# A change to a kernel

A Trainium2 kernel in raw Bass. Each change is traced through the code before it is run; then its result is given, and at the end why.

## The inputs

From the reference program:

~~~python
D_MODEL = 1024
BATCH = 1
SEQ = 1024
DEPTH = 1
DEC_BATCH = 8
DEC_SEQ = 1
PAST_LEN = 4096
PAGE_SIZE = 128
D_MIX = D_MODEL
NSA_WIDTH = D_MIX // 2
SSM_WIDTH = D_MIX - NSA_WIDTH
HEAD_DIM = 64
N_HEADS = NSA_WIDTH // HEAD_DIM
N_KV = 2
GQA = N_HEADS // N_KV
KV_WIDTH = N_KV * HEAD_DIM
N_BRANCH = 3
CMP_BLOCK = 32
SEL_BLOCK = 64
CMP_PER_SEL = SEL_BLOCK // CMP_BLOCK
N_SEL = 16
WINDOW = 512
WIN_QBLOCK = 128
SEL_QCHUNK = 32
SSM_GROUP = 16
N_SSM_GROUPS = SSM_WIDTH // SSM_GROUP
SSM_STATE = 64
N_BUCKETS = 32
MAX_DISTANCE = 128
N_MEM = 256
MEM_HEADS = 4
MEM_HEAD_DIM = 128
MEM_WIDTH = MEM_HEADS * MEM_HEAD_DIM
D_FF = -(-(8 * D_MODEL) // (3 * 256)) * 256
EPS = 1e-6
NEG = -1e30
TINY = 1e-30
FORCE = 1e4
SCALE = HEAD_DIM ** -0.5
MEM_SCALE = MEM_HEAD_DIM ** -0.5
OFF_KVC = NSA_WIDTH
OFF_KVS = OFF_KVC + 2 * KV_WIDTH
OFF_KVW = OFF_KVS + 2 * KV_WIDTH
OFF_GATE = OFF_KVW + 2 * KV_WIDTH
OFF_U = OFF_GATE + N_HEADS * N_BRANCH
IN_COLS = OFF_U + SSM_WIDTH
~~~

The reference program's inputs, by name, type and shape:

~~~text
x_prompt: float32 [1, 1024, 1024]
x_sample: float32 [8, 1, 1024]
cache_kv_cmp: float32 [1, 320, 128, 2, 2, 64]
cache_kv_sel: float32 [1, 320, 128, 2, 2, 64]
cache_kv_win: float32 [1, 8, 512, 2, 2, 64]
state_ssm_re: float32 [1, 8, 32, 64]
state_ssm_im: float32 [1, 8, 32, 64]
cache_mem_kv: float32 [1, 8, 256, 2, 4, 128]
page_table: int32 [8, 32]
mem_prompt: float32 [1, 256, 1024]
w_in: float32 [1, 1024, 1816]
w_out: float32 [1, 1024, 1024]
norm_g: float32 [1, 6, 1024]
grp_norm_g: float32 [1, 1024]
cmp_pos: float32 [1, 2, 32, 64]
cmp_proj: float32 [1, 2, 64, 64]
rel_bias: float32 [32, 8]
ssm_a_re: float32 [1, 32, 64]
ssm_a_im: float32 [1, 32, 64]
ssm_b_re: float32 [1, 32, 64, 16]
ssm_b_im: float32 [1, 32, 64, 16]
ssm_c_re: float32 [1, 32, 16, 64]
ssm_c_im: float32 [1, 32, 16, 64]
ssm_d: float32 [1, 512]
ssm_log_dt: float32 [1, 32]
glu_w: float32 [1, 512, 512]
glu_b: float32 [1, 512]
mem_norm_g: float32 [1, 1024]
xq: float32 [1, 1024, 512]
xkv: float32 [1, 1024, 1024]
xo: float32 [1, 512, 1024]
ffn_wi: float32 [1, 1024, 5632]
ffn_wo: float32 [1, 2816, 1024]
~~~

## The kernel

This version passes the check below. Parts that the changes do not touch are left out, as marked.

~~~python
from contextlib import ExitStack
from math import log, pi
import numpy as np
import concourse.bass as bass
from concourse import mybir
F32 = mybir.dt.float32
F32R = mybir.dt.float32r
I32 = mybir.dt.int32
U32 = mybir.dt.uint32
ALU = mybir.AluOpType
ACT = mybir.ActivationFunctionType
X = mybir.AxisListType.X
P = 128
D = 1024
KD = D // P
T = 1024
NT = T // P
DB = 8
TC = T + DB
CH = TC // 3
HD = 64
NH = 8
NKV = 2
GQ = NH // NKV
KVC = 3 * 2 * NKV * HD
NG = 3 * NH
OFF_U = NH * HD + KVC + NG
CB = 32
WIN = 512
PAST = 4096
PAGE = 128
NPAGE = PAST // PAGE
NSB = PAST // 64
PICK = 13
SLOTS = PICK + 2
PARAM_DMAS = 9
ROWS = 8
LINES = 64 // ROWS
SL = SLOTS * LINES
SK = SL + 1
GAT0 = [11, 11, 10]
NPAIR = 16
L4 = 4
NC = T // L4
NF = 22
DFF = NF * P
FG = 3
NGRP = -(-NF // FG)
FFN_ITEMS = 2 * NF + 4 * NGRP
XH = 4
NM = 256
EPS = 1e-6
TINY = 1e-30
SC = HD ** -0.5
NEG = -1e30 / SC
FLOOR = -1e20 / SC
XSC = P ** -0.5
QS = 4
AHEAD = 2
NPM = AHEAD + 1
VL = T + P - 1
def bucket_ranges():
    n = np.arange(T)
    big = 16 + (np.log(np.maximum(n, 16).astype(np.float32) / 16) / log(8) * 16).astype(np.int32)
    b = np.where(n < 16, n, np.minimum(big, 31))
    return [(int(v), int(np.argmax(b == v)), int(T - 1 - np.argmax(b[::-1] == v))) for v in np.unique(b)]
def token_tile(i):
    return (i * P, P) if i < NT else (T, DB)
def attention_units():
    out = []
    for i in range(NT):
        out.append((i, 0, 0, 0, 4 * (i + 1)))
        for h in range(NH):
            out.append((i, h, 1, 0, P * (i + 1)))
            k0 = max(0, i - 4) * P
            out.append((i, h, 2, k0, P * (i + 1) - k0))
    return out
SUMS_AT = 2
BETWEEN = {SUMS_AT + 3 * 4 * DB + 1 + 2 * b: [("sT", b), ("sP", b)] for b in range(DB)}
BETWEEN.update({122: ["sc"], 124: ["sps", "scT"], 127: ["sov", "ix1"], 130: ["ix2"]})
def ffn_items():
    items = []
    for grp in range(NGRP):
        for k in group_tiles(grp):
            items += [("g", k), ("u", k)]
        items += [("o", grp, m) for m in range(0, 8, 2)]
    return items
def group_tiles(grp):
    return range(grp * FG, min(NF, (grp + 1) * FG))
GLU_AFTER = {4: 2, 9: 3}
KV_AT = {4: 1, 8: 2, 13: 3, 18: 5, 22: 6, 26: 7}
def unit_number(i, h, br):
    return i * (2 * NH + 1) + (2 * h + br if br else 0)
def residual_plan(n):
    order = []
    for i in range(NT + 3):
        if i <= NT:
            order.append((f"b{n}", i))
        if i >= 2:
            order.append((f"f{n}", i - 2))
    return order
def psum_plan():
    order = ["par"] + [("n1", i) for i in range(NT + 1)] + ["C", "h0"]
    order += [("in", m, c) for m in range(4, 8) for c in range(2)]
    order += [("SA", 0)]
    for j in range(NPAIR):
        order += ([("SA", j + 1)] if j + 1 < NPAIR else []) + [("SB", j)]
# ... lines 108 to 113 left out
    order += ["ys", "st"] + [("sst", q) for q in range(4)]
    n = len(attention_units())
    for a in range(n + AHEAD + 1):
        if a < n:
            order.append(("SC", a))
        if AHEAD <= a < n + AHEAD:
            order.append(("TR", a - AHEAD))
        if a > AHEAD:
            order.append(("PV", a - AHEAD - 1))
        order += BETWEEN.get(a, [])
    order += [("glu", m, c) for m in range(2) for c in range(2)]
    order += [("mn", i) for i in range(2)] + [("mk", c) for c in range(8)]
# ... lines 126 to 149 left out
    order += [("b3", i) for i in range(NT + 1)]
    return {k: n for n, k in enumerate(order)}
def hymba_step(nc, x_prompt, x_sample, cache_kv_cmp, cache_kv_sel, cache_kv_win, state_ssm_re, state_ssm_im,
               cache_mem_kv, page_table, mem_prompt, w_in, w_out, norm_g, grp_norm_g, cmp_pos, cmp_proj,
# ... lines 154 to 157 left out
    U = psum_plan()
    AT = attention_units()
    ctx = ExitStack()
    with ctx:
        def sb(name, shape, dt=F32):
            return ctx.enter_context(nc.sbuf_tensor(name, shape, dt))
        def sem(name):
            return ctx.enter_context(nc.semaphore(name))
        ident = sb("ident", [P, P])
        flip = sb("flip", [P, P])
        ones = sb("ones", [P, P])
        same = sb("same", [64, 64])
# ... lines 170 to 180 left out
        csum = sb("csum", [P, 2, 32])
        pblk = sb("pblk", [P, 2, P])
        osT = sb("osT", [P, 3, 64])
        V64 = sb("V64", [64, WIN + 1])
        uS = sb("uS", [P, 4, DB])
        apow = sb("apow", [P, 6, 2, NPAIR])
        line = sb("line", [SL, 64], U32)
        pline = sb("pline", [P, 4, DB], U32)
# ... lines 189 to 197 left out
        A = sb("A", [P, 49504])
        def at(first, *shape):
            n = int(np.prod(shape))
            v = A[:, first:first + n]
            if len(shape) == 2:
                v = v.rearrange("p (a b) -> p a b", b=shape[1])
            elif len(shape) == 3:
                v = v.rearrange("p (a b c) -> p a b c", b=shape[1], c=shape[2])
            elif len(shape) == 4:
                v = v.rearrange("p (a b c d) -> p a b c d", b=shape[1], c=shape[2], d=shape[3])
            return v
        def exact(name, first, *shape, dt=F32R):
            v = nc.alloc_sbuf_tensor_at(name, [P, int(np.prod(shape))], dt, offset=arena_at + 4 * first)[:, :]
            if len(shape) == 2:
                v = v.rearrange("p (a b) -> p a b", b=shape[1])
            return v
        qT = at(26720, 4, TC)
        vkeep = at(8224, NT, 2 * P)
        kTd = exact("kTd", 14368, 2 * NKV, T, dt=F32)
        kH = exact("kH", 33056, 2 * NKV, T)
        kL = exact("kL", 14368, 2 * NKV, T)
        qS = exact("qS", 43296, QS, P)
        U2 = at(10272, NPAIR, NC)
        summ = at(0, DB, 2 * P)
        kcTs = at(2048, DB, P)
        vcs = at(3072, DB, P)
        hT = at(18464, KD, TC)
        wkv = at(26720, KD, KVC + NG)
        gring = [at(30848, ROWS * 256), at(4128, ROWS * 256), at(6176, ROWS * 256)]
        NS = 4
        wring = at(33056, NS, KD, P)
        xin = at(0, NT + 1, D)
        junk = at(10272, D)
        uTm = at(29792, 2, TC)
        kvst = at(47488, 2, KVC + NG)
        posP = at(43872, 256)
        cprod = at(44128, 2, 256)
        prow = at(44896, P)
        drow = at(45024, P)
        dtrow = at(49376, P)
        kvS = kvst[:, NT % 2, 0:KVC]
        H = at(0, NC + 1, 2, NPAIR)
        CP = at(37152, 2, NPAIR, 5, 32)
        Tm = [at(42272, P), at(43296, P)]
        Wm = [at(42400, 2, P), at(43424, 2, P)]
        sTm = [at(4128, 2, P), at(4384, 2, P)]
        posB = at(43872, ROWS, P)
        WT = at(44896, 2, NPAIR, P)
        bb = at(26720, 2, NPAIR, 16)
        braw = at(26720 + 512, 2, NPAIR, 16)
        cc = at(26720 + 1024, 2, NPAIR, 16)
        q = at(26720 + 1536, 4, NPAIR, 16)
        craw = at(26720 + 2560, 8, HD)
        h0row = at(14368, 2, 2048)
        V8 = at(46000, VL)
        prm = at(47200, 16, NPAIR)
        st_rows = at(49280, P)
        sst_rows = at(0, 4 * D)
        r1 = at(44896, 16, 2, 2 * NPAIR)
        turn = A[:, 46400:46400 + 17 * 64].rearrange("p (n a b j) -> p n a b j", n=17, a=2, b=2)
        apw = at(44896 + 1024, 15, 2, NPAIR)
        us3 = at(42656, NPAIR, DB)
        h0T = at(42784, 2, NPAIR, DB)
        hs = at(43040, 2, NPAIR, DB)
        yF = at(44896, 4, TC)
        SQ = at(37152, 4, TC)
        RS = at(41280, TC)
        oF = at(0, 4, TC)
        junkR = at(26720, D)
        dtmp = at(26720 + D, 2, D)
        scr = at(42400, 512)
        junk2 = at(28768, D)
        BT = at(18464, NH, T)
        far = at(37152, NH, P)
        Pm = at(38176, NPM, T)
        PT = at(41248, 2, T)
# ... lines 274 to 334 left out
        PS = ctx.enter_context(nc.psum_tensor("PS", [P, 8, 512], F32))
        def slot(key):
            s = U[key] % 4
            return PS[:, 2 * s:2 * s + 2, :].rearrange("p a b -> p (a b)")
        def chunked(key):
            s = U[key] % 4
            return PS[:, 2 * s:2 * s + 2, 0:CH]
        bias_dram = nc.dram_tensor("bias_by_distance", [NH, VL], F32, kind="Internal").ap()
        win_row = nc.dram_tensor("new_window_row", [DB, 256], F32, kind="Internal").ap()
        sel_row = nc.dram_tensor("new_selected_row", [DB, 256], F32, kind="Internal").ap()
        filled = sem("filled")
# ... lines 346 to 438 left out
        def full(eng, key):
            eng.wait_ge(filled, U[key] + 1)
        def read_out(eng, key):
            eng.wait_ge(emptied[U[key] % 4], U[key] // 4 + 1)
        def free(ins, key):
            ins.then_inc(emptied[U[key] % 4], 1)
        class Own:
            def __init__(self, eng, s):
                self.eng, self.sem, self.n = eng, s, 0
            def step(self, ins):
                ins.then_inc(self.sem, 1)
                self.n += 1
            def settle(self):
                self.eng.wait_ge(self.sem, self.n)
            def then(self, ins):
                self.step(ins)
                self.settle()
# ... lines 456 to 487 left out
        NWO = 8
        def parts_at(n):
            return (wHm[n % 2], wLm[n % 2]) if n < NWO else (wH[n % 2], wL[n % 2])
        def last_unit(item):
            return ("wf", item[1], item[2] + 1, 1) if item[0] == "o" else item + (1,)
        def group_size(item):
            return len(group_tiles(item[1])) * 2 * P if item[0] == "o" else KD * P
        block = ctx.enter_context(nc.Block())
        @block.sync
        def _(sp):
# ... lines 498 to 501 left out
            def state_parameters():
                with nc.allow_non_contiguous_dma(reason="rows of 16 numbers"):
                    for part, src in enumerate((ssm_b_re, ssm_b_im)):
                        sp.dma_start(braw[:, part], src[0].rearrange("(j a) p i -> (a p) j i", a=2)).then_inc(b_in, 16)
                for part, src in enumerate((ssm_c_re, ssm_c_im)):
                    sp.dma_start(craw[:, 4 * part:4 * part + 4],
                                 src[0].rearrange("(q g) i p -> (g i) q p", g=8)).then_inc(c_in, 16)
                for part, src in enumerate((state_ssm_re, state_ssm_im)):
                    sp.dma_start(h0row[0:DB, part], src[0].rearrange("b g p -> b (g p)")).then_inc(c_in, 16)
            def past_parameters():
# ... lines 512 to 520 left out
                for c in range(2):
                    for h in range(2):
                        sp.dma_start(pblk[64 * h:64 * h + 64, c, 64 * h:64 * h + 64], cmp_proj[0, c]).then_inc(pos_in, 16)
            for it, (src, kt, _) in enumerate(stream):
                if it == 2:
# ... lines 526 to 544 left out
        def _(pe):
            item = [0]
            def open_(key):
                if U[key] >= 4:
                    pe.wait_ge(emptied[U[key] % 4], U[key] // 4)
                return slot(key)
            def mm(out, lhsT, rhs, start=True, stop=True):
                return nc.tensor.matmul(out, lhsT=lhsT, rhs=rhs, start=start, stop=stop, skip_group_check=True)
            def tr(out, in_):
                b, n = in_.base_partition(), in_.shape[0]
                return nc.tensor.transpose(out, in_, ident[b:b + n, b:b + n])
            def next_weights():
                it = item[0]
                item[0] += 1
                pe.wait_ge(w_loaded[it % NS], 16 * (it // NS + 1))
                return wring[:, it % NS]
# ... lines 561 to 576 left out
            def exact_products(outs, wh, wl, xh, xl, first, last):
                for n, (w, x) in enumerate(((wl, xh), (wh, xl), (wh, xh))):
                    for c in range(3):
                        ins = mm(outs[c], w, x[:, c * CH:(c + 1) * CH], first and n == 0, last and n == 2)
                        if last and n == 2 and c >= 1:
                            ins.then_inc(filled, 1)
# ... lines 583 to 588 left out
            def norm_transposes(i):
                n = token_tile(i)[1]
                pe.wait_ge(xn_ready, i + 1)
                s = open_(("n1", i))
                for k in range(KD):
                    ins = tr(s[:, k * P:k * P + n], xin[0:n, i, k * P:(k + 1) * P])
                ins.then_inc(filled, 1)
            def kv_transposes(i):
                pe.wait_ge(prod_ready, i + 1)
                s = open_(("kT", i))
                for br in range(2):
                    tr(s[:, br * P:(br + 1) * P], kvst[:, i % 2, 256 * (br + 1):256 * (br + 1) + P])
                for c in range(2):
                    ins = mm(s[:, 256 + 4 * c:260 + 4 * c], cprod[:, i % 2, c * P:(c + 1) * P], block_of[:, :])
                ins.then_inc(filled, 1)
# ... lines 604 to 619 left out
            def s5_matrices(j):
                s = open_(("SA", j))
                for part in range(2):
                    tr(s[:, part * P:(part + 1) * P], WT[:, part, j])
                for l in range(L4):
                    for part in range(2):
                        ins = mm(s[32 * l:32 * l + 32, 512 + 32 * l:640], WT[:, part, j, 96:P],
                                 CP[:, part, j, 0:L4 - l].rearrange("p k c -> p (k c)"), part == 0, part == 1)
                ins.then_inc(filled, 1)
# ... lines 629 to 652 left out
            s = open_("cproj")
            mm(s[:, 0:32], pblk[:, 0], csum[:, 0])
            mm(s[0:32, 32:32 + P], csum[:, 1], pblk[:, 1]).then_inc(filled, 1)
            dense("in", range(4), [KD], lambda k: hT[:, k])
            pe.wait_ge(s5_states, 1)
            for j in range(NPAIR):
# ... lines 659 to 663 left out
                if j >= 8:
# ... lines 665 to 667 left out
                    for c in range(2):
                        ins = mm(s[:, c * 512:(c + 1) * 512], flip[:, :], hank[:, h % 2, c * 512:(c + 1) * 512])
                    ins.then_inc(filled, 1)
            pe.wait_ge(hs_ready, 1)
            s = open_("ys")
            for j in range(NPAIR):
                q, m = j % 4, j // 4
                for part in range(2):
                    ins = mm(s[32 * q:32 * q + 32, m * DB:(m + 1) * DB], CP[:, part, j, 0], hs[:, part, j],
                             part == 0, part == 1)
            ins.then_inc(filled, 1)
            s = open_("st")
            tr(s[0:32, 0:P], H[:, NC].rearrange("p a j -> p (a j)")).then_inc(filled, 1)
            for q in range(4):
                s = open_(("sst", q))
                for n in range(8):
                    r = q * 8 + n
                    ins = tr(s[0:DB, n * P:(n + 1) * P], hs[:, r // NPAIR, r % NPAIR])
                ins.then_inc(filled, 1)
            def compressed_branch(key):
                if key[0] == "sT":
                    b = key[1]
                    pe.wait_ge(summ_ready, b + 1)
                    s = open_(key)
                    for c in range(2):
                        ins = tr(s[:, c * P:(c + 1) * P], summ[:, b, c * P:(c + 1) * P])
                    ins.then_inc(filled, 1)
                elif key[0] == "sP":
                    b = key[1]
                    read_out(pe, ("sT", b))
                    s = open_(key)
                    mm(s[:, 0:P], pblk[:, 0], sTm[b % 2][:, 0])
                    mm(s[:, P:2 * P], sTm[b % 2][:, 1], pblk[:, 1]).then_inc(filled, 1)
                elif key == "sc":
                    read_out(pe, ("sP", DB - 1))
                    read_out(pe, ("sP", DB - 2))
                    pe.wait_ge(qz_ready, 1)
                    s = open_(key)
                    for b in range(DB):
                        ins = mm(s[0:64, 0:P], qz[:, b], kcTs[:, b], b == 0, b == DB - 1)
                    ins.then_inc(filled, 1)
                elif key == "sps":
                    pe.wait_ge(pc_ready, 1)
                    s = open_(key)
                    mm(s[0:64, 0:P], same[:, :], Pc[0:64]).then_inc(filled, 1)
                elif key == "scT":
                    s = open_(key)
                    tr(s[:, 0:64], Pc[0:64]).then_inc(filled, 1)
                elif key == "sov":
                    read_out(pe, "scT")
                    s = open_(key)
                    for b in range(DB):
                        ins = mm(s[:, b * 8:b * 8 + 8], vcs[:, b], PcT[:, b * 8:b * 8 + 8])
                    ins.then_inc(filled, 1)
                elif key == "ix1":
                    pe.wait_ge(phys_ready, 1)
                    s = open_(key)
                    tr(s[0:SLOTS, 0:64], phys[0:64, 0:SLOTS]).then_inc(filled, 1)
                elif key == "ix2":
                    read_out(pe, "ix1")
                    s = open_(key)
                    mm(s[0:SL, 0:64], spread[:, :], p15[0:SLOTS]).then_inc(filled, 1)
            n_at = len(AT)
            for a in range(n_at + AHEAD + 1):
                if a < n_at:
                    i, h, br, k0, nk = AT[a]
                    lo = 64 * (h % 2)
                    s = open_(("SC", a))
                    if br == 0:
                        for h in range(NH):
                            lo, c = 64 * (h % 2), 512 * (h % 2) + h // 2 * CB
                            ins = mm(s[:, c:c + nk], qT[lo:lo + 64, h // 2, i * P:(i + 1) * P],
                                     kcT[lo:lo + 64, h // GQ, 0:nk])
                    else:
                        n = (br - 1) * NKV + h // GQ
# ... lines 743 to 745 left out
                        if br == 1:
                            pe.wait_ge(q_lo, u + 1)
                        for c in range(0, nk, 512):
                            w = min(512, nk - c)
                            mm(s[:, c:c + w], qS[:, u % QS], kL[:, n, k0 + c:k0 + c + w], True, False)
                            ins = mm(s[:, c:c + w], qS[:, u % QS], kH[:, n, k0 + c:k0 + c + w], False, True)
                    ins.then_inc(filled, 1)
                t = a - AHEAD
                if 0 <= t < n_at:
                    nk = AT[t][4]
                    pe.wait_ge(exp_ready, t + 1)
                    s = open_(("TR", t))
                    if AT[t][2] == 0:
                        for h in range(NH):
                            c = (h % 2 * 4 + h // 2) * nk
                            ins = tr(s[0:nk, h * P:(h + 1) * P], Pm[:, t % NPM, c:c + nk])
                    else:
                        for c in range(0, nk, P):
                            ins = tr(s[:, c:c + P], Pm[:, t % NPM, c:c + P])
                    ins.then_inc(filled, 1)
                t -= 1
                if t >= 0:
                    i, h, br, k0, nk = AT[t]
                    g = h // GQ
                    read_out(pe, ("TR", t))
                    s = open_(("PV", t))
                    if br == 0:
                        for h in range(NH):
                            g = h // GQ
                            ins = mm(s[:, h * HD:(h + 1) * HD], PT[0:nk, t % 2, h * P:(h + 1) * P],
                                     vc[0:nk, g * HD:(g + 1) * HD])
                    else:
                        tiles, c = nk // P, (br - 1) * P + g * HD
                        for n in range(tiles):
                            ins = mm(s[:, 0:HD], PT[:, t % 2, n * P:(n + 1) * P], vkeep[:, k0 // P + n, c:c + HD],
                                     n == 0, n == tiles - 1)
                    ins.then_inc(filled, 1)
                for key in BETWEEN.get(a, []):
                    compressed_branch(key)
            pe.wait_ge(gelu_ready, 1)
# ... lines 786 to 1015 left out
        def _(pool):
# ... lines 1017 to 1023 left out
            own.step(g.memset(qz[:, :, :], 0.0))
            g.memset(pblk[:, :, :], 0.0).then_inc(pblk_zero, 1)
            own.settle()
            g.affine_select(out=ident[:, :], in_=ident[:, :], compare_op=ALU.not_equal, fill=1.0, base=0,
# ... lines 1028 to 1078 left out
            def bias_rows(h):
                pool.dma_start(hank[:, h % 2], bass.AP(bias_dram.tensor, h * VL, [[1, P], [1, T]]))\
                    .then_inc(hank_in[h % 2], 16)
# ... lines 1082 to 1088 left out
            def past_line(n):
                if n >= 3:
                    pool.wait_ge(gat_used, n - 2)
                pool.indirect_dma_start(out=gring[n % 3], out_offset=None, in_=pool_c,
                                        in_offset=bass.IndirectOffsetOnAxis(ap=pline[:, n // DB, n % DB:n % DB + 1], axis=0))\
                    .then_inc(gat[n % 3], 16)
            def weigh_line(n):
                k, b = n // DB, n % DB
                if n + 1 < 4 * DB:
                    past_line(n + 1)
                if b == 0:
                    if k:
                        pool.wait_ge(weighted, n)
                    for c in range(2):
                        pool.dma_start(posB[:, :, c * HD:(c + 1) * HD],
                                       bass.AP(cmp_pos.tensor, (c * CB + k * ROWS) * HD,
                                               [[0, P], [HD, ROWS], [1, HD]])).then_inc(posB_in, 16)
# ... lines 1106 to 1126 left out
            def gather(n):
                b, gg = n // 2, n % 2
                col = b * 8 + 4 * gg
                pool.indirect_dma_start(out=gring[n % 3][0:SL], out_offset=None, in_=pool_s,
                                        in_offset=bass.IndirectOffsetOnAxis(ap=line[:, col:col + 1], axis=0))\
                    .then_inc(gat[n % 3], 16)
                pool.dma_start(gring[n % 3][SL:SK, 0:256], sel_row[b:b + 1]).then_inc(gat[n % 3], 16)
# ... lines 1134 to 1183 left out
        def _(act):
            own = Own(act, act_own)
            a_ = nc.scalar
            def f(out, in_, func=ACT.Copy, **kw):
                return a_.activation(out, in_, func, **kw)
            ng = norm_g[0].rearrange("n (k p) -> (n k) p", p=P)
            act.dma_start(prow[0:48], ng).then_inc(params, 16)
# ... lines 1191 to 1200 left out
            def mean_square(i):
                n = token_tile(i)[1]
                act.wait_ge(x_in[i], 16)
                own.then(f(junk[0:n], xin[0:n, i], ACT.Square, accum_out=st[0:n, i:i + 1]))
                f(st[0:n, 16 + i:17 + i], st[0:n, i:i + 1], ACT.Sqrt, scale=1.0 / D, bias=eps_c[0:n]).then_inc(rt_ready, 1)
# ... lines 1206 to 1214 left out
            for half in range(2):
                for part in range(2):
                    s = slot("C")[0:HD, part * 512:part * 512 + 512]\
                        .rearrange("p (q g i) -> p q g i", g=2, i=16)[:, :, half]
                    ins = f(cc[64 * half:64 * half + 64, part], s)
                    free(ins, "C") if half and part else own.step(ins)
            full(act, "h0")
            free(f(h0T.rearrange("p a j b -> p (a j b)"), slot("h0")[:, 0:2 * NPAIR * DB]), "h0")
            def dense_out(stage, m, dst):
                for c in range(2):
                    key = (stage, m, c)
                    full(act, key)
                    if c == 0:
                        ins = f(dst[:, 0:2 * CH].rearrange("p (a n) -> p a n", a=2), chunked(key))
                    else:
                        ins = f(dst[:, 2 * CH:TC], chunked(key)[:, 0])
                    free(ins, key)
# ... lines 1232 to 1235 left out
            def s5_out(j):
                key = ("SA", j)
                full(act, key)
                if j >= 2:
                    full(act, ("SB", j - 2))
                s = slot(key)
                own.step(f(Wm[j % 2].rearrange("p a c -> p (a c)"), s[:, 0:256]))
                for l in range(L4):
                    ins = f(Tm[j % 2][32 * l:32 * l + 32, 32 * l:P], s[32 * l:32 * l + 32, 512 + 32 * l:640])
                    free(ins, key) if l == L4 - 1 else own.step(ins)
# ... lines 1246 to 1270 left out
            free(f(vc[:, :], slot("cproj")[0:32, 32:32 + P]), "cproj")
            for m in range(4):
                dense_out("in", m, qT[:, m])
            own.settle()
            f(kH, kTd).then_inc(k_hi, 1)
            for h in range(NH):
                full(act, ("bt", h))
                free(f(BT[:, h], slot(("bt", h))), ("bt", h))
            full(act, "st")
            own.step(f(st_rows[0:32], slot("st")[0:32, 0:P]))
            free(f(tinyf[0:32, 8:9], slot("st")[0:32, 0:1]), "st")
            act.wait_ge(own.sem, own.n)
            act.sem_inc(states_staged, 1)
            for q_ in range(4):
                key = ("sst", q_)
                full(act, key)
                free(f(sst_rows[0:DB, q_ * D:(q_ + 1) * D], slot(key)[0:DB]), key)
            for q_ in range(4):
                read_out(act, ("sst", q_))
            act.sem_inc(states_staged, 1)
            def softmax_rows(n, src_ready, stat, x, s, scale=SC):
                act.wait_ge(src_ready, n)
                f(x, x, ACT.Exp, bias=st[0:s, 33:34], scale=scale, accum_out=st[0:s, 34:35]).then_inc(stat, 1)
            def compressed_branch(key):
                if key[0] == "sT":
                    b = key[1]
                    full(act, key)
                    if b >= 2:
                        full(act, ("sP", b - 2))
                    free(f(sTm[b % 2].rearrange("p a c -> p (a c)"), slot(key)[:, 0:256]), key)
                elif key[0] == "sP":
                    b = key[1]
                    full(act, key)
                    own.step(f(kcTs[:, b], slot(key)[:, 0:P]))
                    free(f(vcs[:, b], slot(key)[:, P:2 * P]), key)
                elif key == "sps":
                    softmax_rows(1, pw_raw, pw_exp, Pc[0:64], 64)
                elif key == "scT":
                    full(act, key)
                    free(f(PcT, slot(key)[:, 0:64]), key)
                elif key == "sov":
                    full(act, key)
                    free(f(osT[:, 0], slot(key)[:, 0:64]), key)
                elif key == "ix1":
                    full(act, key)
                    free(f(p15[0:SLOTS], slot(key)[0:SLOTS, 0:64]), key)
            def weights_hi(n):
                item, it = split[n]
                act.wait_ge(w_loaded[it % NS], 16 * (it // NS + 1))
                if n >= 2:
                    full(act, last_unit(split[n - 2][0]))
                size = group_size(item)
                f(parts_at(n)[0][:, 0:size], wRaw[:, it % NS, 0:size]).then_inc(w_hi, 1)
            act.wait_ge(y_ready, 1)
            f(yF, yF, ACT.Gelu_apprx_tanh).then_inc(gelu_ready, 1)
            act.wait_ge(states_out, 64)
            n_at = len(AT)
            def queries_hi(u):
                i, h = u // NH, u % NH
                lo = 64 * (h % 2)
                if u >= QS:
                    full(act, ("SC", unit_number((u - QS) // NH, (u - QS) % NH, 2)))
                f(qS[lo:lo + 64, u % QS], qT[lo:lo + 64, h // 2, i * P:(i + 1) * P]).then_inc(q_hi, 1)
            for u in range(2):
                queries_hi(u)
            for a in range(n_at + AHEAD + 1):
                if a < n_at:
                    i, h, br, _, nk = AT[a]
                    if br == 1 and i * NH + h + 2 < NT * NH:
                        queries_hi(i * NH + h + 2)
                if a < n_at and br == 0:
                    act.wait_ge(c_raw, i + 1)
                    f(Pm[:, a % NPM, 0:NH * nk], Pm[:, a % NPM, 0:NH * nk], ACT.Exp, scale=SC).then_inc(exp_ready, 1)
                elif a < n_at:
                    r = a % 8 + (40 if br == 2 and i >= 4 else 0)
                    read_out(act, ("SC", a))
                    f(Pm[:, a % NPM, 0:nk], Pm[:, a % NPM, 0:nk], ACT.Exp, bias=st[:, r:r + 1], scale=-1.0,
                      accum_out=st[:, 16 + a % 8:17 + a % 8]).then_inc(exp_ready, 1)
                t = a - AHEAD
                if 0 <= t < n_at:
                    key, nk = ("TR", t), AT[t][4]
                    full(act, key)
                    if t >= 2:
                        full(act, ("PV", t - 2))
                    rows, w = (nk, NH * P) if AT[t][2] == 0 else (P, nk)
                    free(f(PT[0:rows, t % 2, 0:w], slot(key)[0:rows, 0:w]), key)
                for key in BETWEEN.get(a, []):
                    compressed_branch(key)
            def glu_out(m):
                for c in range(2):
                    key = ("glu", m, c)
                    full(act, key)
                    if c == 0:
                        ins = f(oF[:, m, 0:2 * CH].rearrange("p (a n) -> p a n", a=2), chunked(key), ACT.Sigmoid,
                                bias=cols[:, 64 + m:65 + m])
                    else:
                        ins = f(oF[:, m, 2 * CH:TC], chunked(key)[:, 0], ACT.Sigmoid, bias=cols[:, 64 + m:65 + m])
                    free(ins, key)
# ... lines 1369 to 1425 left out
            def input_hi(i):
                c0, r = token_tile(i)
                read_out(act, ("f2", i))
                f(hH[:, :, c0:c0 + r], hRaw[:, :, c0:c0 + r]).then_inc(h_hi, 1)
# ... lines 1430 to 1449 left out
                def first(i):
                    r = token_tile(i)[1]
                    full(act, (f"b{n}", i))
                    own.then(f(junkR[0:r], slot((f"b{n}", i))[0:r], ACT.Square, accum_out=st[0:r, i:i + 1]))
                    f(st[0:r, 16 + i:17 + i], st[0:r, i:i + 1], ACT.Sqrt, scale=1.0 / D, bias=eps_c[0:r]).then_inc(res_stat, 1)
# ... lines 1455 to 1516 left out
        def _(dve):
            own = Own(dve, dve_own)
            v = nc.vector
            def tt(out, a, b, op=ALU.mult):
                return v.tensor_tensor(out, a, b, op)
# ... lines 1522 to 1535 left out
            def whole(o):
                return [(o, lambda x: x)]
            def bcast(col, shape, axis=-1):
                return col.unsqueeze(axis).to_broadcast(shape)
# ... lines 1540 to 1543 left out
            def normalise(i):
                n = token_tile(i)[1]
                dve.wait_ge(rt_ready, i + 1)
                own.then(v.reciprocal(st[0:n, 32 + i:33 + i], st[0:n, 16 + i:17 + i]))
                v.tensor_scalar(xin[0:n, i], xin[0:n, i], st[0:n, 32 + i:33 + i], None, ALU.mult).then_inc(xn_ready, 1)
            def features(i):
                c0, n = token_tile(i)
                full(dve, ("n1", i))
                s = slot(("n1", i)).rearrange("p (k t) -> p k t", k=KD)[:, :, 0:n]
                free(tt(hT[:, :, c0:c0 + n], s, bcast(cols[:, 0:8], [P, KD, n])), ("n1", i))
# ... lines 1554 to 1563 left out
            TWO_PI = [6.28125, 0.0019350051879882812, 3.0199159819567e-07]
# ... lines 1565 to 1629 left out
            def halves(dst):
                return [(dst(g)[64 * g:64 * g + 64], lambda x, g=g: x[64 * g:64 * g + 64]) for g in range(2)]
# ... lines 1632 to 1636 left out
            def states_in(m):
                for c in range(2):
                    read_out(dve, ("in", 4 + m, c))
                for q_ in range(4):
                    src = uTm[32 * q_:32 * q_ + 32, m % 2]
                    for l in range(L4):
                        own.step(v.tensor_copy(U2[32 * l:32 * l + 32, 4 * m + q_], src[:, l:T:L4]))
                    own.step(v.tensor_copy(us3[96:P, 4 * m + q_], src[:, T:TC]))
                own.settle()
                v.tensor_copy(uS[:, m], uTm[:, m % 2, T:TC]).then_inc(uT_ready, 1)
# ... lines 1647 to 1674 left out
            def kv_rows(i):
                dve.wait_ge(kv_ready, i + 1)
                own.step(v.tensor_copy(vkeep[:, i].rearrange("p (a c) -> p a c", a=2),
                                       kvst[:, i % 2, 256:768].rearrange("p (a b c) -> p a b c", a=2, b=2)[:, :, 1]))
                if i >= 2:
                    full(dve, ("kT", i - 2))
                tt(cprod[:, i % 2], kvst[:, i % 2, 0:256], posP).then_inc(prod_ready, 1)
# ... lines 1682 to 1696 left out
            def advance(dst, src, n, m):
                shape = [P, m, 2, 2 * NPAIR]
                mat = turn[:, n].rearrange("p a b j -> p a (b j)").unsqueeze(1).to_broadcast(shape)
                own.then(tt(r1[:, 0:m],
                            src.rearrange("p m b j -> p m (b j)").unsqueeze(2).to_broadcast(shape), mat))
                own.then(tt(dst, dst, r1[:, 0:m, :, 0:NPAIR], ALU.add))
                own.then(tt(dst, dst, r1[:, 0:m, :, NPAIR:], ALU.add))
# ... lines 1704 to 1759 left out
            def softmax_in(out, x, bias, release=None):
                ins = v.tensor_tensor_reduce(out=out, in0=x, in1=bias, scale=1.0, scalar=FLOOR, op0=ALU.add,
                                             op1=ALU.max, accum_out=st[0:64, 32:33])
                if release:
                    free(ins, release)
                    read_out(dve, release)
                v.tensor_scalar(st[0:64, 33:34], st[0:64, 32:33], -SC, None, ALU.mult).then_inc(pw_raw, 1)
            def softmax_out(n, x):
                dve.wait_ge(pw_exp, n)
                own.then(v.tensor_scalar(st[0:64, 35:36], st[0:64, 34:35], TINY, None, ALU.max))
                own.then(v.reciprocal(st[0:64, 36:37], st[0:64, 35:36]))
                return v.tensor_scalar(x, x, st[0:64, 36:37], None, ALU.mult)
            def sum_lines(n, part):
                k, b = n // DB, n % DB
                flat = gring[n % 3]
                if part == 0:
                    dve.wait_ge(gat[n % 3], 16 * (n // 3 + 1))
                    dve.wait_ge(posB_in, 32 * (k + 1))
                    r = flat.rearrange("p (r c g d) -> p (r c) g d", r=ROWS, c=2, g=2)
                    tt(r, r, posB.rearrange("p r (c d) -> p (r c) d", c=2).unsqueeze(2)
                       .to_broadcast([P, 2 * ROWS, NKV, HD])).then_inc(weighted, 1)
                elif part == 1:
                    dve.wait_ge(weighted, n + 1)
                    own.step(tt(flat[:, 0:1024], flat[:, 0:1024], flat[:, 1024:2048], ALU.add))
                else:
                    own.settle()
                    own.then(tt(flat[:, 0:512], flat[:, 0:512], flat[:, 512:1024], ALU.add))
                    if k == 0:
                        tt(summ[:, b], flat[:, 0:256], flat[:, 256:512], ALU.add).then_inc(gat_used, 1)
                    else:
                        own.then(tt(flat[:, 0:256], flat[:, 0:256], flat[:, 256:512], ALU.add))
                        tt(summ[:, b], summ[:, b], flat[:, 0:256], ALU.add).then_inc(gat_used, 1)
                    if k == 3:
                        dve.wait_ge(gat_used, n + 1)
                        dve.sem_inc(summ_ready, 1)
            def compressed_branch(key):
                if key == "sc":
                    full(dve, key)
                    dve.wait_ge(V64_in, 16)
                    own.step(v.tensor_copy(cbias[0:64, 0:112], V64[:, 0:1].to_broadcast([64, 112])))
                    own.step(v.tensor_copy(cbias[0:64, 112:P], V64[:, 31::CB][:, 0:16]))
                    own.settle()
                    softmax_in(Pc[0:64], slot("sc")[0:64, 0:P], cbias[0:64], "sc")
                elif key == "sps":
                    softmax_out(1, Pc[0:64]).then_inc(pc_ready, 1)
                    full(dve, "sps")
                    free(v.tensor_reduce(score[0:64], slot("sps")[0:64, 0:P].rearrange("p (j a) -> p j a", a=2), X, ALU.add), "sps")
                    read_out(dve, "sps")
                    own.step(v.memset(score[0:64, 0:1], -1.0))
                    own.then(v.memset(score[0:64, NSB - 1:NSB], -1.0))
                    own.then(v.max(top[0:64, 0:8], score[0:64]))
                    own.step(v.max_index(topi[0:64, 0:8], top[0:64, 0:8], score[0:64]))
                    own.step(v.match_replace(out=score2[0:64], in_to_replace=top[0:64, 0:8], in_values=score[0:64], imm_value=-1.0))
                    own.settle()
                    own.then(v.max(top[0:64, 8:16], score2[0:64]))
                    own.then(v.max_index(topi[0:64, 8:16], top[0:64, 8:16], score2[0:64]))
                    own.then(v.tensor_copy(pick[0:64], topi[0:64]))
                    own.step(v.memset(pick[0:64, PICK:PICK + 1], 0.0))
                    own.step(v.memset(pick[0:64, PICK + 1:PICK + 2], float(NSB - 1)))
                    own.step(v.tensor_scalar(jphys[0:64].rearrange("p (j a) -> p j a", a=2)[:, :, 0], ptrow[:, :], 2.0, None, ALU.mult))
                    own.step(v.tensor_scalar(jphys[0:64].rearrange("p (j a) -> p j a", a=2)[:, :, 1], ptrow[:, :], 2.0, 1.0, ALU.mult, ALU.add))
                    own.settle()
                    s3 = [64, SLOTS, 64]
                    own.step(tt(onehot[0:64], bcast(pick[0:64, 0:SLOTS], s3), jota[:, :].unsqueeze(1).to_broadcast(s3), ALU.is_equal))
                    own.step(v.tensor_scalar(is62[0:64, 0:PICK], pick[0:64, 0:PICK], float(NSB - 2), None, ALU.is_equal))
                    own.settle()
                    own.then(tt(onehot[0:64], onehot[0:64], jphys[0:64].unsqueeze(1).to_broadcast(s3)))
                    v.tensor_reduce(phys[0:64, 0:SLOTS], onehot[0:64], X, ALU.add).then_inc(phys_ready, 1)
                elif key == "ix2":
                    full(dve, "ix2")
                    free(v.tensor_scalar(line[:, :], slot("ix2")[0:SL, 0:64], 8.0, tinyf[0:SL, 2:3], ALU.mult, ALU.add), "ix2")
                    read_out(dve, "ix2")
                    dve.sem_inc(line_ready, 1)
            dve.wait_ge(states_out, 64)
            dve.wait_ge(far_ready, NH)
            n_at = len(AT)
            def queries_lo(u):
                i, h = u // NH, u % NH
                lo = 64 * (h % 2)
                dve.wait_ge(q_hi, u + 1)
                tt(qS[64 - lo:128 - lo, u % QS], qT[lo:lo + 64, h // 2, i * P:(i + 1) * P], qS[lo:lo + 64, u % QS],
                   ALU.subtract).then_inc(q_lo, 1)
            for u in range(2):
                queries_lo(u)
            for a in range(n_at + AHEAD + 1):
                if a < n_at:
                    i, h, br = AT[a][0:3]
                    if br == 1 and i * NH + h + 2 < NT * NH:
                        queries_lo(i * NH + h + 2)
                t = a - AHEAD - 1
                if t + 1 >= 0 and t + 1 < n_at:
                    rn = (t + 1) % 8
                    dve.wait_ge(exp_ready, t + 2)
                    i, _, br, _, nk = AT[t + 1]
                    if br == 0:
                        own.then(v.tensor_reduce(cst[:, 1], Pm[:, (t + 1) % NPM, 0:NH * nk]
                                                 .rearrange("p (h n) -> p h n", n=nk), X, ALU.add))
                        own.step(v.tensor_scalar(cst[:, 1], cst[:, 1], TINY, None, ALU.max))
                    else:
                        own.step(v.tensor_scalar(st[:, 24 + rn:25 + rn], st[:, 16 + rn:17 + rn], TINY, None, ALU.max))
                if a < n_at:
                    i, h, br, k0, nk = AT[a]
                    r = a % 8
                    key = ("SC", a)
# ... lines 1864 to 1870 left out
                    if br == 0:
                        pm = Pm[:, a % NPM, 0:NH * nk].rearrange("p (h n) -> p h n", n=nk)
                        for odd in range(2):
                            ins = tt(pm[:, 4 * odd:4 * odd + 4],
                                     s[:, 512 * odd:512 * odd + 4 * CB].rearrange("p (h n) -> p h n", n=CB)[:, :, 0:nk],
                                     BT[:, odd::2, x0 + CB - 1::CB][:, :, 0:nk], ALU.add)
                            free(ins, key) if odd else own.step(ins)
                        own.settle()
                        read_out(dve, key)
                        own.then(v.tensor_reduce(cst[:, 0], pm, X, ALU.max))
                        own.then(v.tensor_scalar(cst[:, 0], cst[:, 0], FLOOR, None, ALU.max))
                        tt(pm, pm, bcast(cst[:, 0], [P, NH, nk]), ALU.subtract).then_inc(c_raw, 1)
                    else:
                        bias = BT[:, h, x0 + k0:x0 + k0 + nk]
                        if br == 2 and i >= 4:
                            own.then(v.tensor_tensor_reduce(out=Pm[:, a % NPM, 0:P], in0=s[:, 0:P], in1=far[:, h],
                                                            scale=-SC, scalar=start, op0=ALU.add, op1=ALU.min,
                                                            accum_out=mx))
                            start, done, bias = mx, P, bias[:, P:]
                        free(v.tensor_tensor_reduce(out=Pm[:, a % NPM, done:nk], in0=s[:, done:nk], in1=bias, scale=-SC,
                                                    scalar=start, op0=ALU.add, op1=ALU.min,
                                                    accum_out=mx if not done else st[:, 40 + r:41 + r]), key)
                if t + 1 >= 0 and t + 1 < n_at:
                    own.settle()
                    if AT[t + 1][2] == 0:
# ... lines 1896 to 1898 left out
                if t >= 0:
                    i, h, br, k0, nk = AT[t]
                    key = ("PV", t)
                    r = t % 8
                    full(dve, key)
                    o = oN[:, i, h * HD:(h + 1) * HD]
                    p_ = slot(key)[:, 0:HD]
                    w = st[:, 56 + r:57 + r]
                    if br == 0:
                        dve.wait_ge(dve_gate, t + 1)
                        free(tt(oN[:, i].rearrange("p (h d) -> p h d", h=NH),
                                slot(key)[:, 0:NH * HD].rearrange("p (h d) -> p h d", h=NH),
                                bcast(cst[:, 2], [P, NH, HD])), key)
                    else:
                        read_out(dve, ("PV", unit_number(i, h, br - 1)))
                        dve.wait_ge(dve_gate, t + 1)
                        free(v.scalar_tensor_tensor(o, p_, w, o, ALU.mult, ALU.add), key)
                if t + 1 >= 0 and t + 1 < n_at:
                    own.settle()
                    i, h, br = AT[t + 1][0:3]
                    if br == 0:
                        for odd in range(2):
                            ins = tt(cst[:, 2, odd::2], cst[:, 1, 4 * odd:4 * odd + 4], gates[:, i, 3 * odd::6])
                            own.step(ins) if not odd else ins.then_inc(dve_gate, 1)
                    else:
                        tt(st[:, 56 + rn:57 + rn], st[:, 48 + rn:49 + rn], gates[:, i, 3 * h + br:3 * h + br + 1])\
                            .then_inc(dve_gate, 1)
                if 0 <= a - SUMS_AT < 3 * 4 * DB:
                    sum_lines((a - SUMS_AT) // 3, (a - SUMS_AT) % 3)
                for key in BETWEEN.get(a, []):
                    compressed_branch(key)
            for i in range(2):
                dve.wait_ge(mem_stat, i + 1)
                own.then(v.reciprocal(st[:, 32 + i:33 + i], st[:, 16 + i:17 + i]))
                v.tensor_scalar(mrow[:, i], mrow[:, i], st[:, 32 + i:33 + i], None, ALU.mult).then_inc(mem_norm, 1)
            for i in range(2):
                full(dve, ("mn", i))
                free(tt(memT[:, :, i * P:(i + 1) * P], slot(("mn", i)).rearrange("p (k t) -> p k t", k=KD),
                        bcast(cols[:, 56:64], [P, KD, P])), ("mn", i))
            far_bias = V64[:, 0:1]
            own.step(v.tensor_copy(sbias[0:64], far_bias.to_broadcast([64, ROWS * SK]).rearrange("p (r c) -> p r c", r=ROWS)))
            own.settle()
            last_block = V64[:, WIN - 64:WIN].rearrange("p (c r) -> p r c", r=ROWS)
            prev_block = V64[:, WIN - 128:WIN - 64]
            own.step(v.tensor_copy(sbias[0:64, :, (SLOTS - 1) * LINES:SL], last_block))
            own.step(v.tensor_scalar(prev_less[0:64], prev_block, far_bias, None, ALU.subtract))
            own.step(v.tensor_copy(sbias[0:64, 0, SL:SK], V64[:, WIN:WIN + 1]))
            own.step(v.memset(sbias[0:64, 1:ROWS, SL:SK], NEG))
            own.settle()
            s4 = [64, PICK, LINES]
            for r in range(ROWS):
                diff = prev_less[0:64].rearrange("p (c r) -> p r c", r=ROWS)[:, r].unsqueeze(1).to_broadcast(s4)
                own.then(tt(sdiff[0:64], bcast(is62[0:64, 0:PICK], s4), diff))
                own.then(tt(sbias[0:64, r, 0:PICK * LINES].rearrange("p (s c) -> p s c", c=LINES),
                            sbias[0:64, r, 0:PICK * LINES].rearrange("p (s c) -> p s c", c=LINES), sdiff[0:64], ALU.add))
            full(dve, "wS")
# ... lines 1955 to 2000 left out
            def weights_lo(n):
                item, it = split[n]
                dve.wait_ge(w_hi, n + 1)
                size = group_size(item)
                wh, wl = parts_at(n)
                tt(wl[:, 0:size], wRaw[:, it % NS, 0:size], wh[:, 0:size], ALU.subtract).then_inc(w_lo, 1)
# ... lines 2007 to 2025 left out
                def add(i):
                    r = token_tile(i)[1]
                    key = (f"b{n}", i)
                    dve.wait_ge(res_stat, base + i + 1)
                    own.then(v.reciprocal(st[0:r, 9 + i % 2:10 + i % 2], st[0:r, 16 + i:17 + i]))
                    if i >= 2:
                        dve.wait_ge(*((res_sum, base + i - 1) if n < 3 else (out_ready, i - 1)))
                    free(v.scalar_tensor_tensor(dtmp[0:r, i % 2], slot(key)[0:r], st[0:r, 9 + i % 2:10 + i % 2], grow[0:r],
                                                ALU.mult, ALU.mult), key)
                    read_out(dve, key)
                    tt(x1[0:r, i], x1[0:r, i], dtmp[0:r, i % 2], ALU.add).then_inc(res_sum if n < 3 else out_ready, 1)
                def scale(i):
                    r = token_tile(i)[1]
                    dve.wait_ge(res_stat2, base + i + 1)
                    own.then(v.reciprocal(st[0:r, 11 + i % 2:12 + i % 2], st[0:r, 48 + i:49 + i]))
                    if i >= 2:
                        full(dve, (f"f{n}", i - 2))
                    v.tensor_scalar(tb[0:r, i % 2], x1[0:r, i], st[0:r, 11 + i % 2:12 + i % 2], None, ALU.mult)\
                        .then_inc(res_norm, 1)
                def forward(i):
                    c0, r = token_tile(i)
                    key = (f"f{n}", i)
                    full(dve, key)
                    free(tt((hT if n == 1 else hRaw)[:, :, c0:c0 + r], slot(key).rearrange("p (k t) -> p k t", k=KD)[:, :, 0:r],
                            bcast(cols[:, 16 * n:16 * n + 8], [P, KD, r])), key)
                def input_lo(i):
                    c0, r = token_tile(i)
                    dve.wait_ge(h_hi, i + 1)
                    tt(hL[:, :, c0:c0 + r], hRaw[:, :, c0:c0 + r], hH[:, :, c0:c0 + r], ALU.subtract).then_inc(h_lo, 1)
# ... lines 2055 to 2139 left out
_INPUTS = ["x_prompt", "x_sample", "cache_kv_cmp", "cache_kv_sel", "cache_kv_win", "state_ssm_re", "state_ssm_im",
# ... lines 2141 to 2143 left out
_OUTPUTS = [(1, T, D), (DB, 1, D), (1, 1, T, 2, NKV, HD), (1, 1, T, 2, NKV, HD), (1, 1, WIN, 2, NKV, HD),
            (1, 1, 32, 64), (1, 1, 32, 64), (1, 1, NM, 2, XH, P), (1, DB, 1, 2, NKV, HD), (1, DB, 1, 2, NKV, HD),
            (1, DB, WIN, 2, NKV, HD), (1, DB, 32, 64), (1, DB, 32, 64)]
def kernel(**inputs):
# ... lines 2148 to 2151 left out
    for name in _INPUTS:
        a = np.ascontiguousarray(inputs[name])
        arrays[f"in_{name}"] = a
        args.append(nc.dram_tensor(f"in_{name}", a.shape, mybir.dt.from_np(a.dtype), kind="ExternalInput").ap())
    for i, shape in enumerate(_OUTPUTS):
        args.append(nc.dram_tensor(f"out_{i}", shape, F32, kind="ExternalOutput").ap())
# ... lines 2158 to 2161 left out
~~~

## The check

Each version is built for the chip and then run in the instruction-level simulator with its race detector on. The run must end, and the outputs must be finite and agree with the reference within bounds. A version can fail by a data race, a semaphore race, a deadlock, NaN or inf, wrong values, a read of memory that it has not written, or a refusal by the build. The simulator fills memory that was never written with NaN and refuses most reads of bytes that still belong to an earlier tile.

## Change 1, to the kernel above

~~~diff
--- before.py
+++ after.py
@@ -75,9 +75,18 @@
             k0 = max(0, i - 4) * P
             out.append((i, h, 2, k0, P * (i + 1) - k0))
     return out
-SUMS_AT = 2
-BETWEEN = {SUMS_AT + 3 * 4 * DB + 1 + 2 * b: [("sT", b), ("sP", b)] for b in range(DB)}
-BETWEEN.update({122: ["sc"], 124: ["sps", "scT"], 127: ["sov", "ix1"], 130: ["ix2"]})
+def line_starts():
+    cost = [1000 + nk for _, _, _, _, nk in attention_units()]
+    total, gone, starts = sum(cost[2:126]), 0, []
+    for a in range(2, 126):
+        if len(starts) < 4 * DB and gone >= total * len(starts) / (4 * DB) and (not starts or a >= starts[-1] + 3):
+            starts.append(a)
+        gone += cost[a]
+    return starts
+LINE_AT = line_starts()
+SUMS = {a + part: (n, part) for n, a in enumerate(LINE_AT) for part in range(3)}
+BETWEEN = {LINE_AT[3 * DB + b] + 3: [("sT", b), ("sP", b)] for b in range(DB)}
+BETWEEN.update({131: ["sc"], 133: ["sps", "scT"], 135: ["sov", "ix1"], 137: ["ix2"]})
 def ffn_items():
     items = []
     for grp in range(NGRP):
@@ -240,7 +249,7 @@
         CP = at(37152, 2, NPAIR, 5, 32)
         Tm = [at(42272, P), at(43296, P)]
         Wm = [at(42400, 2, P), at(43424, 2, P)]
-        sTm = [at(4128, 2, P), at(4384, 2, P)]
+        sTm = [flip[:, :], apow[:, 0:4].rearrange("p a b c -> p (a b c)")]
         posB = at(43872, ROWS, P)
         WT = at(44896, 2, NPAIR, P)
         bb = at(26720, 2, NPAIR, 16)
@@ -696,8 +705,8 @@
                     b = key[1]
                     read_out(pe, ("sT", b))
                     s = open_(key)
-                    mm(s[:, 0:P], pblk[:, 0], sTm[b % 2][:, 0])
-                    mm(s[:, P:2 * P], sTm[b % 2][:, 1], pblk[:, 1]).then_inc(filled, 1)
+                    mm(s[:, 0:P], pblk[:, 0], sTm[0])
+                    mm(s[:, P:2 * P], sTm[1], pblk[:, 1]).then_inc(filled, 1)
                 elif key == "sc":
                     read_out(pe, ("sP", DB - 1))
                     read_out(pe, ("sP", DB - 2))
@@ -1295,9 +1304,10 @@
                 if key[0] == "sT":
                     b = key[1]
                     full(act, key)
-                    if b >= 2:
-                        full(act, ("sP", b - 2))
-                    free(f(sTm[b % 2].rearrange("p a c -> p (a c)"), slot(key)[:, 0:256]), key)
+                    if b >= 1:
+                        full(act, ("sP", b - 1))
+                    own.step(f(sTm[0], slot(key)[:, 0:P]))
+                    free(f(sTm[1], slot(key)[:, P:2 * P]), key)
                 elif key[0] == "sP":
                     b = key[1]
                     full(act, key)
@@ -1923,8 +1933,8 @@
                     else:
                         tt(st[:, 56 + rn:57 + rn], st[:, 48 + rn:49 + rn], gates[:, i, 3 * h + br:3 * h + br + 1])\
                             .then_inc(dve_gate, 1)
-                if 0 <= a - SUMS_AT < 3 * 4 * DB:
-                    sum_lines((a - SUMS_AT) // 3, (a - SUMS_AT) % 3)
+                if a in SUMS:
+                    sum_lines(*SUMS[a])
                 for key in BETWEEN.get(a, []):
                     compressed_branch(key)
             for i in range(2):
~~~

### Trace

**Step 1. The diff, hunk by hunk.**
- `SUMS_AT` is removed. `line_starts()`, `LINE_AT` and `SUMS` are added, and the keys of `BETWEEN` change. `BETWEEN` feeds `psum_plan` (slots `U[key] % 4`), PE, ACT and DVE.
- `sTm` moves from the arena at 4128..4640 to `flip` [128,128] and the first 128 columns of `apow`. It becomes two halves of a single buffer.
- PE `sP` takes `sTm[0]` and `sTm[1]`.
- ACT `sT` does two copies, waits for `("sP", b - 1)`, and frees the slot on the second copy.
- DVE calls `sum_lines(*SUMS[a])` when `a in SUMS`.

**Step 2. Does `line_starts` give 32 starts, with none colliding?**
There are 17 units per tile and 136 in all. Tile costs are 19052, 21104, 23156, 25208, 27260, 28288 and 29316; units 119..125 cost 1032 + 3·(2024 + 1640) = 12024. Less `cost[0] + cost[1]` = 2132, `total` = 183276, or 5727.4 per line.

First trips: `gone` = 0 at a=2 gives start 0. Units of 1128 need six to pass 5727, so start 1 is at 8.

Last trips: start 31 needs at most 5727.4 left over. Units 123, 124, 125 leave 5304 and unit 122 would leave 7328, so start 31 = 123. Start 30 needs at most 11454.75: at 120, 10992 is left; at 119, 12024. It is 120. Continuing back: 117, 113, 110, 107, 104, 100 for starts 29 to 24.

The spacing test never binds. A start overshoots its threshold by less than 2024, so the next needs over 3703 of cost, and two units give at most 3664. Hence 32 starts, each three or more apart, and no two keys of `SUMS` coincide. `LINE_AT[3 * DB + b]` exists up to index 31.

**Step 3. The keys of `BETWEEN`.**
`LINE_AT[24 + b] + 3` gives 103, 107, 110, 113, 116, 120, 123, 126: distinct, and all below 131. The later keys are 131, 133, 135, 137. The loops run `range(n_at + AHEAD + 1)` = 0..138 on PE, ACT, DVE and in the plan, so 137 is reached. The same dictionary drives all four, so the plan and PE's opening order agree.

**Step 4. Does `sT` run ahead of its sum?**
For b=0, n=24 has parts at 100, 101, 102. Part 2 ends with `dve.wait_ge(gat_used, n + 1)` and `dve.sem_inc(summ_ready, 1)` at a=102. PE reaches `sT` 0 at 103 and waits `summ_ready` ≥ 1. For b=7, part 2 is at 125 and `sT` at 126. DVE's trip 102 needs only PE work of trips up to 102, so PE's wait closes no cycle. Writing `summ[:, 1]` later touches other columns than `summ[:, 0]`.

**Step 5. Slots, deadlock in the middle.**
At a=103 PE opens SC103 (u), TR101, PV100, `sT` (u+3), `sP` (u+4). `sP` needs SC103 emptied, which DVE's body of 103 does without `sP`. `sP` also waits `read_out(pe, ("sT", b))`, met by ACT in its own `sT`, before ACT waits on `sP`. ACT's new wait is `full(act, ("sP", b - 1))`, filled at an earlier trip: for b=1, 103 before 107. No cycle.

**Step 6. Slots, deadlock at the end.**
At 131 DVE consumes `sc` and raises `pw_raw`. At 133 ACT does its exponential, DVE `softmax_out` raises `pc_ready`, and PE then fills `sps` (u+3) and `scT` (u+4, needing SC133, emptied by DVE's body). SC134 needs TR131, emptied by ACT in trip 133 before `sps`. PV131 (u+7) needs `sps` emptied, which DVE does in its branch at 133. SC135 (u+8) needs `scT`, emptied by ACT at 133. `phys_ready` is raised at 133, `ix1` is at 135, and `ix2` at 137 waits `read_out(pe, "ix1")`. At 136..138 there is no SC; TR135 falls in trip 137 and PV135 in 138. It closes.

**Step 7. Why `sTm` had to move, and whether its old bytes matter.**
`gring[1]` is `at(4128, ...)`, 4128..6176. Lines with n % 3 = 1 still use it up to trip 125, while `sT` starts at 103. The old place would have been overwritten; the new one is outside the arena.

**Step 8. Is `flip` free?**
Its printed reader is `mm(..., flip[:, :], hank[...])` for the eight `bt` keys. ACT passes `full(act, ("bt", h))` for every h before attention, so PE's reads have completed before ACT writes at 103. `flip` is F32 [P, P], the shape the copy and the matmul take.

**Step 9. Is `apow` free?**
`apow[:, 0:4]` is 4·2·16 = 128 contiguous columns of 192, so the flattening is legal and F32. Its readers are in left-out lines. A DVE reader before attention is ordered: ACT waits `c_raw` and `emptied` from later DVE instructions, and the Trainium skill's PSUM page calls the ScalarE and VectorE queues strict FIFO, with engine-attached increments firing on completion. Whether a reader comes after trip 103 is not printed; no printed line has one.

**Step 10. One buffer instead of two: write after read, and read after write.**
ACT writes b after `full(act, ("sP", b - 1))`; that `filled` sits on the second matmul of `sP`, and the skill's TensorE page says matmuls complete in program order, so both halves have been read. For the other way, PE waits only for the second copy's `emptied`. The first copy is earlier on the same strict FIFO, so its completion precedes. The slot is also released only by the second copy, so PE cannot refill the bank under the first. The products are unchanged: `pblk[:, 0]` with half 0, and half 1 with `pblk[:, 1]`.

**Step 11. Lifetimes stretched from trip 97 to 125.**
`posB` is 43872..44896; `qS` ends at 43808 and `yF` starts at 44896. `gring[0]` is 30848..32896, between `qT` (ends 30848) and `kH` (33056). `gring[2]` ends at 8224, where `vkeep` begins. `PT` ends at 43296. `oF` = 0..4128 covers `summ`, `kcTs`, `vcs`; its first write follows `full(act, ("glu", 0, 0))`, after `sov` in PE order. Loads placed by left-out lines cannot be checked.

**Step 12. Pool pacing.**
`past_line` waits `gat_used` ≥ n-2 and `posB` reloads wait `weighted` ≥ n. DVE still raises one of each per line in order, so slower sums only delay Pool. The total counts (32 each) are unchanged, so later waits keep their values.

**Step 13. Weighing.**
No printed line fails. The riskiest new access is ACT writing `flip` and `apow` during attention. For `flip`, `full(act, ("bt", h))` closes it; reuse is closed by `full(act, ("sP", b - 1))`. What remains is an unseen reader of `apow`, an unseen load into the stretched regions, or an unseen use of `SUMS_AT`. The forecast is that the version passes.

Verdict before the run: it passes the check (chance of passing: 83 in 100).

### Result

The version passed the check. It also gave the right result on a Trainium2 chip.

## Why change 1 passed

A near version failed with a data race:

~~~text
RaceCondition: Single-core race (core 0)
WRITE(A) without proper synchronization with prior op WRITE(A) that updates gat1 to 160, but this WRITE only waited on gat1 >= 144. The prior op is SDMA packets on SWDGE queue 0 (qPoolDynamic) engines 0,1,2,3,4,5,6,7,8,9,10,11,12,13,14,15 (#75 on engine 0).
Prior Instruction I-11627 :  PL DMACopy out=[dt.float32@A_set+4128:[[49504, 128], [1, 2048]]] in=[dt.float32@in_cache_kv_cmp_set:[[2048, 5120], [1, 2048]], dt.uint32@pline_set+28:[[32, 128], [1, 1]], R[Pool_last_index_11625]] queue=qPoolDynamic mode=Copy oob_is_err=True cce_op=AluOpType.bypass single_packet=False ant_dge_precooked=False  update:S[gat1]+=16
[cut]
~~~

From that version to this one:

~~~diff
--- before.py
+++ after.py
@@ -250,5 +250,5 @@
         Tm = [at(42272, P), at(43296, P)]
         Wm = [at(42400, 2, P), at(43424, 2, P)]
-        sTm = [at(4128, 2, P), at(4384, 2, P)]
+        sTm = [flip[:, :], apow[:, 0:4].rearrange("p a b c -> p (a b c)")]
         posB = at(43872, ROWS, P)
         WT = at(44896, 2, NPAIR, P)
@@ -706,6 +706,6 @@
                     read_out(pe, ("sT", b))
                     s = open_(key)
-                    mm(s[:, 0:P], pblk[:, 0], sTm[b % 2][:, 0])
-                    mm(s[:, P:2 * P], sTm[b % 2][:, 1], pblk[:, 1]).then_inc(filled, 1)
+                    mm(s[:, 0:P], pblk[:, 0], sTm[0])
+                    mm(s[:, P:2 * P], sTm[1], pblk[:, 1]).then_inc(filled, 1)
                 elif key == "sc":
                     read_out(pe, ("sP", DB - 1))
@@ -1305,7 +1305,8 @@
                     b = key[1]
                     full(act, key)
-                    if b >= 2:
-                        full(act, ("sP", b - 2))
-                    free(f(sTm[b % 2].rearrange("p a c -> p (a c)"), slot(key)[:, 0:256]), key)
+                    if b >= 1:
+                        full(act, ("sP", b - 1))
+                    own.step(f(sTm[0], slot(key)[:, 0:P]))
+                    free(f(sTm[1], slot(key)[:, P:2 * P]), key)
                 elif key[0] == "sP":
                     b = key[1]
~~~

The riskiest place is where ACT stages the transposed sums. `past_line` still loads `gring[1]`, words 4128 to 6176, until line 31, whose parts run at trips 123 to 125, while `sT` now starts at trip 103. The new line `sTm = [flip[:, :], apow[:, 0:4]...]` takes the staging out of that ring.

The near version kept `at(4128, 2, P)` and `at(4384, 2, P)`, both inside `gring[1]`. Its message names the load at `A_set+4128` with offsets `pline_set+28`, which is line 28, the tenth on `gat1`, bringing it to 160. The later WRITE had waited only for 144, the ninth, line 25. That WRITE is cut; it is likely ACT's `sT` copy for b = 1, 2 or 3, which `summ_ready` orders only after lines 25 to 27.

The old kernel began `sT` at trip 99, after the last sum part at 97, so the ring was idle.

The new single pair is reused safely: `full(act, ("sP", b - 1))` holds ACT until PE's second product is complete. Earlier reads of `flip` end before `full(act, ("bt", h))` passes.

The deciding rule comes from the message: a write must wait for the DMA write to the same bytes. The near version on a chip: not run.

The trace in hindsight. The forecast was right. Step 7 decided it, placing the old `sTm` inside `gring[1]`, in use until trip 125 while `sT` begins at 103; step 10 closed the single-buffer reuse. The starts recount to 100, 104, 107, 110, 113, 117, 120, 123, and `total` to 183276. Step 9 rested on left-out lines for later readers of `apow`, and step 11 for loads into the stretched regions. The pass settles both doubts for the simulated run, along with the unseen use of `SUMS_AT`; the chip result was also right.

To carry over. When a schedule change stretches a DMA ring's life over a later stage, check every buffer aliased onto that ring. A wait for one line's sum does not cover the later load already issued into the same slot.
